# A change to a kernel

A Trainium2 kernel in Tile. Each change is traced through the code before it is run; then its result is given, and at the end why.

## The inputs

From the reference program:

~~~python
D_MODEL = 1024
BATCH = 1
SEQ = 512
DEPTH = 2
GRID_W = 64
CTX_LEN = 256
N_EVEN = (DEPTH + 1) // 2
N_ODD = DEPTH // 2
NA_HEADS = 8
HEAD_DIM = D_MODEL // (2 * NA_HEADS)
NA_WIDTH = NA_HEADS * HEAD_DIM
NA_WIN_H = 8
NA_WIN_W = 16
SC_WIDTH = D_MODEL - NA_WIDTH
SC_CONV = 3
HY_WIDTH = D_MODEL // 2
HY_ORDER = 2
HY_SHORT = 3
HY_BANDS = 16
HY_EMB = 1 + 2 * HY_BANDS
HY_FFN = 64
HY_TARGET = 1e-2
HY_FAST = 0.3
HY_SLOW = 1.5
HY_MAX_DECAY = math.log(HY_TARGET) / HY_FAST
HY_MIN_DECAY = math.log(HY_TARGET) / HY_SLOW
CF_WIDTH = D_MODEL - HY_WIDTH
CF_CONV_WIDTH = 31
EVEN_IN = 3 * NA_WIDTH + 3 * SC_WIDTH
ODD_IN = 3 * HY_WIDTH + 2 * CF_WIDTH
N_GROUPS = 4
EXPERTS_PER_GROUP = 4
N_EXPERTS = N_GROUPS * EXPERTS_PER_GROUP
TOP_K = 2
D_EXPERT = D_MODEL // 4
RMS_EPS = 1e-6
LN_EPS = 1e-5
NEG_INF = -1e30
kernel_name = 'hybrid_natten_hyena_conformer_hmoe_dit'
~~~

The reference program's inputs, by name, type and shape:

~~~text
x: float32 [1, 512, 1024]
c: float32 [1, 1024]
ctx: float32 [1, 256, 1024]
c_ctx: float32 [1024]
ada_w: float32 [2, 1024, 6144]
ada_b: float32 [2, 6144]
norm1_g: float32 [2, 1024]
norm2_g: float32 [2, 1024]
w_in_even: float32 [1, 1024, 3072]
qn_g: float32 [1, 64]
kn_g: float32 [1, 64]
na_rpb: float32 [1, 8, 15, 31]
sc_conv_w: float32 [1, 3, 512]
w_in_odd: float32 [1, 1024, 2560]
hy_short_w: float32 [1, 3, 1536]
hy_w1: float32 [1, 33, 64]
hy_b1: float32 [1, 64]
hy_w2: float32 [1, 64, 64]
hy_b2: float32 [1, 64]
hy_w3: float32 [1, 64, 2048]
hy_freq: float32 [1, 2, 64]
hy_bias: float32 [1, 2, 512]
cf_conv_w: float32 [1, 31, 512]
cf_conv_b: float32 [1, 512]
cf_ln_g: float32 [1, 512]
cf_ln_b: float32 [1, 512]
w_out: float32 [2, 1024, 1024]
moe_w_group: float32 [2, 1024, 4]
moe_b_group: float32 [2, 4]
moe_w_router: float32 [2, 1024, 16]
moe_b_router: float32 [2, 16]
moe_w_gate: float32 [2, 16, 1024, 256]
moe_w_up: float32 [2, 16, 1024, 256]
moe_w_down: float32 [2, 16, 256, 1024]
~~~

## The kernel

This version passes the check below. Parts that the changes do not touch are left out, as marked.

~~~python
import math
from contextlib import ExitStack
import numpy as np
import concourse.bass as bass
import concourse.tile as tile
from concourse import mybir
F32 = mybir.dt.float32
F32R = mybir.dt.float32r
F16 = mybir.dt.float16
I32 = mybir.dt.int32
AF = mybir.ActivationFunctionType
ALU = mybir.AluOpType
AX = mybir.AxisListType
PSUM = bass.MemoryType.PSUM
DRAM = bass.MemoryType.DRAM
RMS_EPS = 1e-6
LN_EPS = 1e-5
WIN0 = (0, 64, 192, 256)
PAT = (0, 1, 1, 2)
PRE = [1.1, 1.1, 0.6]
PLO = (0, 0)
# ... lines 22 to 28 stand in the diff
CX = [2, 4]
NXS = (0, 1)
LF = 2
RG = [2, 4]
KS = 4
UA = 0
HMS = [[3], [3]]
HW = 512
XE = [2, 2]
HB = [2, 2]
LA = [1, 1]
EH = [9, 9]
FX = [1, 1]
XB = [1, 1]
XO = [1, 0]
FW = [0.5, 0]
GD = 0
DE = [[], []]
PB = (4, 2, 2)
SX = 1
FB = 4
FC = 0
LATEST = 1
SB = 2
QC = 0
FE = 0
FU = [[0, 1, 3, 4, 5, 6, 7, 8, 9, 10, 11, 12, 13, 14, 15], [1, 2, 3, 5, 6, 8, 9, 10, 11, 12, 13, 15, 16]]
PM = 1
PU = [[], []]
# ... lines 58 to 62 left out
class Build:
# ... lines 64 to 78 left out
    def pool(self, st, name, bufs=1, **kw):
        return st.enter_context(self.tc.tile_pool(name=name, bufs=bufs, **kw))
    def setup(self, st):
        nc, A = self.nc, self.A
        self.cp = self.pool(st, "cp")
        self.rawp = self.pool(st, "raw", 5)
# ... lines 85 to 87 left out
        self.ps = self.pool(st, "ps", 2, space=PSUM)
# ... lines 89 to 110 left out
        return self.ps.tile([128, 512], F32, tag="mm", name="mm", bufs=PB[0])
    def trt(self):
        return self.ps.tile([128, 512], F32, tag="tr", name="tr", bufs=PB[1])
    def sct(self):
        return self.ps.tile([128, 512], F32, tag="sc", name="sc", bufs=PB[2])
    def raw_load(self, src):
        raw = self.rawp.tile([128, 1024], F32, tag="raw", name="raw")
        self.nc.sync.dma_start(raw, src)
        return raw
# ... lines 120 to 127 left out
    def chunk(self, w, c0, us=range(4)):
        res = []
        for u in us:
            raw = self.raw_load(w[c0 // 512, u])
            res.append(self.split(raw.rearrange("p (k c) -> p k c", k=2)))
        return res
    def mm3(self, ps, lh, ll, rh, rl, first, last):
        nc = self.nc
        nc.tensor.matmul(ps, lh, rh, start=first, stop=False)
        nc.tensor.matmul(ps, lh, rl, start=False, stop=False)
        return nc.tensor.matmul(ps, ll, rh, start=False, stop=last)
    def proj_tok(self, uh, ul, W, t, ks=range(8), at=8, mid=None):
        ps = self.mmt()
        with ExitStack() as st:
            for n, k in enumerate(ks):
                if n == at:
                    st.enter_context(self.tc.issue_after(mid().ins))
                wh, wl = W[k // 2]
                sl = slice(t * 128, t * 128 + 128)
                self.mm3(ps, uh[k][:, sl], ul[k][:, sl], wh[:, k % 2, :], wl[:, k % 2, :], k == ks[0], k == ks[-1])
        return ps
    def proj_ch(self, uh, ul, w, c0, lo_engine=None):
        v3 = lambda r: r.rearrange("p (k c) -> p k c", k=8)
        raw = self.raw_load(w[c0 // 128])
        wh, wl = self.split(v3(raw), lo_engine)
        ps = self.mmt()
        for k in range(8):
            self.last_mm = self.mm3(ps, wh[:, k, :], wl[:, k, :], uh[k], ul[k], k == 0, k == 7)
# ... lines 156 to 177 left out
    def ada(self, l, j):
        nc, A = self.nc, self.A
        bias = self.ada_bias(l, j)
        ps = self.mmt()
        for k in range(8):
            raws = []
            for h in range(2):
                raws.append(self.spare.pop(0) if self.spare else self.rawp.tile([128, 1024], F32, tag="raw", name="raw"))
                if self.spare:
                    self.spare.append(raws[-1])
# ... lines 188 to 194 left out
    def ada_sums(self, l, j):
        nc, A = self.nc, self.A
        bias = self.ada_bias(l, j)
        for h in range(2):
            acc = self.ep2.tile([128, 1024], F32, tag="adaacc", name="adaacc", bufs=1)
            c0 = j * 2048 + h * 1024
            for k in range(8):
                if l and j:
                    raw = self.wp.tile([128, 1024], F32, tag=("whi", "wlo")[k % 2], name="adaw")
                else:
                    raw = self.spare.pop(0)
                    self.spare.append(raw)
                nc.sync.dma_start(raw, A["ada_w"][l, k * 128:k * 128 + 128, c0:c0 + 1024])
                if k == 0:
                    nc.vector.tensor_scalar(acc, raw, self.cT[:, k, 0:1], None, op0=ALU.mult)
                else:
                    nc.vector.scalar_tensor_tensor(acc, raw, self.cT[:, k, 0:1], acc, op0=ALU.mult, op1=ALU.add)
# ... lines 212 to 215 left out
            with self.tc.issue_after(self.last_mm.ins) if l else ExitStack():
                for g in (2 * h, 2 * h + 1):
                    nc.tensor.matmul(ps[32 * g:32 * g + 32, :], self.onec.to_broadcast([128, 32]), acc[:, (g % 2) * 512:(g % 2) * 512 + 512],
# ... lines 219 to 229 left out
    def ada_done(self, l, j, ps, bias):
        nc, A = self.nc, self.A
        rows = bias
        nc.vector.tensor_tensor(rows, ps, bias, op=ALU.add)
        if j == 0:
            self.gain_rows(A["norm1_g"], l, 64, rows)
        elif j == 2:
            self.gain_rows(A["norm2_g"], l, 0, rows)
        nc.sync.dma_start(self.adad[l][j], rows[0:128:32, :])
# ... lines 239 to 242 left out
    def ada_first(self, i0, n, srcs, raws):
        nc = self.nc
        w = 128 * n
        for src, raw in zip(srcs, raws):
            self.ada_load = nc.sync.dma_start(raw, src)
        yield
        ps = self.sct()
# ... lines 250 to 253 left out
        rows = self.ep2.tile([128, 512], F32, tag="adar", name="adaq", bufs=1)
        nc.scalar.copy(rows[:, 0:w], ps[:, 0:w])
        pt = self.sct()
        for s in range(2):
            for c in range(n):
                nc.tensor.matmul(pt[:, 2 * (n * s + c):2 * (n * s + c) + 2], rows[:, c * 128:c * 128 + 128],
                                 self.sel2[:, s, :], start=True, stop=True)
        cols = self.cols[0]
        for s in range(2):
            i = 8 * s + i0
            nc.vector.tensor_tensor(cols[:, i:i + n, :], pt[:, 2 * n * s:2 * n * s + 2 * n].rearrange("p (a b) -> p a b", b=2),
                                    self.adc[:, i:i + n, None].to_broadcast([128, n, 2]), op=ALU.add)
        nc.vector.scalar_tensor_tensor(cols[:, i:i + n, :], cols[:, i:i + n, :], 1.0,
                                       self.adc[:, 16 + i0:16 + i0 + n, None].to_broadcast([128, n, 2]),
                                       op0=ALU.add, op1=ALU.mult)
    def gain_rows(self, src, l, p0, rows):
# ... lines 270 to 273 left out
        nc.vector.scalar_tensor_tensor(rows[p0:p0 + 64], rows[p0:p0 + 64], 1.0, g[p0:p0 + 64],
                                       op0=ALU.add, op1=ALU.mult)
    def bcast(self, l, i, o):
        src = self.adad[l][i // 2][2 * (i % 2):2 * (i % 2) + 2, :].rearrange("a b -> (a b)")
        self.nc.gpsimd.dma_start(o, src.rearrange("(o n) -> o n", o=1).to_broadcast([128, 1024]))
# ... lines 279 to 285 left out
    def u_tiles(self, n, name):
        kk = 16 // n
        ts = [[self.bp.tile([128, kk, 128 * n], F32R, tag="b8", name=name) for _ in range(2)] for _ in range(8 // kk)]
        return [[ts[k // kk][i][:, k % kk, :] for k in range(8)] for i in range(2)]
    def u_T(self, tiles, cols, i, hs, ls, ks, grid=False):
        nc = self.nc
        w = 128 * len(tiles)
        for k in ks:
            ps = self.trt()
# ... lines 295 to 305 left out
    def head_norm(self, ps, dst):
# ... lines 307 to 312 left out
        nc.vector.tensor_tensor(dst.rearrange("p (h d) -> p h d", d=64), ps.rearrange("p (h d) -> p h d", d=64),
                                r[:, :, None].to_broadcast([128, 8, 64]), op=ALU.mult)
# ... lines 315 to 320 left out
    def even(self, st):
# ... lines 322 to 346 left out
        W = self.chunk(we, 512, (0,))
# ... lines 348 to 354 left out
        def context(q):
            if q == CX[0]:
                for t in range(2):
                    with self.tc.issue_after(self.ada_load.ins):
# ... lines 359 to 363 left out
        for n, ks in enumerate(steps):
            if ks:
# ... lines 366 to 369 left out
                if n < 3:
                    with self.tc.issue_after(self.ada_load.ins):
                        W += self.chunk(we, 512, (n + 1,))
                self.u_T(xs, self.cols[0], 0, uh, ul, ks)
            if n:
                context(n - 1)
                for k in steps[n - 1]:
                    for t in range(4):
                        sl = slice(t * 128, t * 128 + 128)
                        self.mm3(pk[t], uh[k][:, sl], ul[k][:, sl], W[k // 2][0][:, k % 2, :], W[k // 2][1][:, k % 2, :],
# ... lines 380 to 383 left out
        with self.tc.issue_after(self.ada_load.ins):
# ... lines 385 to 396 left out
        W = WV
# ... lines 398 to 405 left out
        W = self.chunk(we, 0)
# ... lines 407 to 409 left out
        def rel_bias(c):
            for i, b in enumerate(bias[2 * (c % 2):2 * (c % 2) + 2]):
                nc.gpsimd.dma_start(b[:, 0:3, :], A["rpb"][2 * c + i])
                b4 = b[:, 0:3, :].rearrange("p a (k r) -> p a k r", r=8)
                nc.gpsimd.tensor_tensor(b4, b4, mask[:, :, :, None].to_broadcast([128, 3, 32, 8]), op=ALU.add)
        def prep(c):
# ... lines 416 to 419 left out
            for n0, tiles in ((0, kn[0:4]), (512, kn[4:6])):
                pt = self.mmt() if PM else self.trt()
                w = 128 * len(tiles)
                for t, x in enumerate(tiles):
                    nc.tensor.transpose(pt[:, t * 128:t * 128 + 128], x[:, sl], self.ident)
                for i in range(2):
                    r = slice(64 * i, 64 * i + 64)
                    nc.scalar.activation(ks[0:64, i, n0:n0 + w], pt[r, :w], AF.Copy, scale=gq[r, 1:2])
                    nc.vector.scalar_tensor_tensor(ks[64:128, i, n0:n0 + w], pt[r, :w], gq[r, 1:2],
                                                   ks[0:64, i, n0:n0 + w], op0=ALU.mult, op1=ALU.subtract)
            pt = self.mmt() if PM else self.trt()
            for t in range(4):
                nc.tensor.transpose(pt[:, t * 128:t * 128 + 128], qn[t][:, sl], self.ident)
            for i in range(2):
                r = slice(64 * i, 64 * i + 64)
                for h in (slice(0, 64), slice(64, 128)):
                    nc.scalar.activation(qs[h, i, 0, :], pt[r, :], AF.Copy, scale=gq[r, 0:1])
                nc.vector.scalar_tensor_tensor(qs[0:64, i, 1, :], pt[r, :], gq[r, 0:1], qs[0:64, i, 0, :],
# ... lines 438 to 477 left out
        def scores(qk, j, zs):
            qs, ks, bs = qk
            pes = []
            for i in range(2):
# ... lines 482 to 486 left out
                pt = PAT[j]
                bsl = bs[i][:, pt:4:3 - pt, :]
                t = next(turn)
# ... lines 490 to 495 left out
                pes.append(pe)
            return pes
        def values(c, j, pes, pv):
            pts = []
            for i, pe in enumerate(pes):
                tp = self.trt()
# ... lines 502 to 508 left out
                pts.append(pT)
            for bl in range(4):
                for i in range(2):
                    h = 2 * c + i
                    v = vblk[j][bl] if bl < 2 else vt[:, 2 + bl, :]
                    nc.tensor.matmul(pv[64 * i:64 * i + 64, j * 128:j * 128 + 128], v[:, h * 64:h * 64 + 64],
                                     pts[i][:, bl, :], start=(bl == 0), stop=(bl == 3))
        ya = [self.bp.tile([128, 4, 512], F32R, tag="b8", name="ya") for _ in range(2)]
        zsum = lambda: ep2.tile([128, 8], F32, tag="z", name="z", bufs=2)
        zs, turn = [zsum()], iter(("pe", "pe", "pe", "pe", "gb", "gc") * 6)
        pes = [scores(qk, 0, zs[0]), scores(qk, 1, zs[0])]
        for n in range(16):
            c, j = n // 4, n % 4
            if j == 0:
                pv = self.mmt()
            if j == 1 and c < 3:
                qk2 = prep(c + 1)
            if j == 2 and c < 3:
                qk = qk2
                zs.append(zsum())
                if c < 2:
                    rel_bias(c + 2)
            if n < 14:
                pes.append(scores(qk, (j + 2) % 4, zs[-1]))
# ... lines 533 to 537 left out
            values(c, j, pes.pop(0), pv)
            if j == 3:
# ... lines 540 to 542 left out
                for m in range(8):
                    i, q = m % 2, slice(m // 2 * 128, m // 2 * 128 + 128)
                    nc.tensor.matmul(zb[64 * i:64 * i + 64, q], z[:, m:m + 1].to_broadcast([128, 64]), self.ident,
# ... lines 546 to 548 left out
                nc.vector.tensor_tensor(y, pv, y, op=ALU.mult)
# ... lines 550 to 553 left out
    def fwd_dft(self, D, se, sd, dst, pool):
# ... lines 555 to 557 left out
        for c, s in enumerate((se, sd)):
# ... lines 559 to 572 left out
            else:
                self.defer.append(sums)
# ... lines 575 to 593 left out
    def filters(self, pool):
# ... lines 595 to 599 left out
        for h in range(2):
            dl = self.fp.tile([128, 512], F32, tag="f2", bufs=2, name="delta")
            nc.gpsimd.dma_start(dl[:, 0:256], self.A["delta"][0:1, h * 256:h * 256 + 256].to_broadcast([128, 256]))
# ... lines 603 to 606 left out
    def taps(self, o, h, decay):
# ... lines 608 to 615 left out
        wh, wl = self.seq(3, F32R), self.fp.tile([64, 512], F32R, name="wl", tag="tacc", bufs=1)
        nc.scalar.copy(wh, sd)
        nc.vector.tensor_tensor(wl, sd[0:64], wh[0:64], op=ALU.subtract)
# ... lines 619 to 622 left out
        for r in range(4):
            ps = self.sct()
            nc.tensor.matmul(ps, hv[:, r, :], wh, start=True, stop=False)
            nc.tensor.matmul(ps, hv[0:64, r, :], wl, start=False, stop=True)
            nc.vector.tensor_tensor(ed[:, r], ps.rearrange("p (a b) -> p a b", a=2),
                                    decay[r // 2][:, r % 2, None, :].to_broadcast([128, 2, 256]), op=ALU.mult)
# ... lines 629 to 635 left out
        ps = self.sct()
# ... lines 637 to 686 left out
    def long_conv(self, D, Di, src, T, A_, yout):
        nc = self.nc
        ur = self.odd2.tile([128, 4, 256], F32, tag="ur", name="ur", bufs=1)
        for j in range(2):
            pt = self.trt()
            for r in range(4):
                nc.tensor.transpose(pt[:, r * 128:r * 128 + 128], src[j][:, r * 128:r * 128 + 128], self.ident)
            nc.scalar.copy(ur[:, :, j * 128:j * 128 + 128], pt.rearrange("p (r c) -> p r c", r=4))
# ... lines 695 to 725 left out
        nc.vector.tensor_tensor(sg, ps, sg, op=ALU.mult)
# ... lines 727 to 740 left out
    def odd(self, st):
# ... lines 742 to 756 left out
        def P(c):
# ... lines 758 to 760 left out
        def hyena(i, dst, s):
            self.short_conv(P(i * 512 + s * 128), hsw, 4 * i + s, dst[:, s, :])
        def conf(s):
            sg = self.odd2.tile([128, 512], F32, tag="sg", name="sg", bufs=1)
            nc.scalar.activation(sg, P(2048 + s * 128), AF.Sigmoid)
            ca[s] = self.conformer(s, P(1536 + s * 128), sg, cf, wide)
# ... lines 767 to 785 left out
        def norm():
# ... lines 787 to 789 left out
            for s in range(4):
                nc.tensor.matmul(mu, self.onec.to_broadcast([128, 128]), ca[s], start=(s == 0), stop=(s == 3))
# ... lines 792 to 800 left out
            for t in range(4):
                nc.tensor.matmul(rs[:, t * 128:t * 128 + 128], r[:, t:t + 1].to_broadcast([128, 128]), self.ident,
# ... lines 803 to 837 left out
    def rows(self, x, l, t):
        return x.rearrange("(r c) d -> c r d", r=8)[16 * t:16 * t + 16] if l else x[t * 128:t * 128 + 128, :]
    def mid(self, st, l):
        nc, A = self.nc, self.A
        mp = self.pool(st, f"mid{l}")
        m2 = self.pool(st, f"midb{l}", 2)
        self.layer = l
        self.mr = self.pool(st, f"mr{l}", MR[l])
        xsrc = A["x_p"] if l == 0 else self.xd
        gb, xr = [], []
        def residual():
            for t in range(4):
                if not XB[l]:
                    xr.append(self.mr.tile([128, 1024], F32, tag="mr", name=f"xr{t}"))
                else:
                    if t % 2 == 0:
                        two = self.bp.tile([128, 2, 1024], F32, tag="b8", name="xr")
                    xr.append(two[:, t % 2, :])
                nc.sync.dma_start(xr[t], xsrc[t * 128:t * 128 + 128, :])
        for i in range(4):
# ... lines 858 to 861 left out
            gb.append(two[:, i % 2, :])
# ... lines 863 to 867 left out
        nc.gpsimd.dma_start(cst, A["br"][l:l + 1, :].to_broadcast([128, 20]))
# ... lines 869 to 873 left out
        pc = self.trt()
        for k in range(8):
            nc.tensor.matmul(pc[:, 0:20], ab[:, 1, k:k + 1].to_broadcast([128, 128]), wr[:, k, :],
# ... lines 877 to 879 left out
        nc.vector.tensor_tensor(wa, wr, ab[:, 0, :, None].to_broadcast([128, 8, 20]), op=ALU.mult)
# ... lines 881 to 887 left out
        slot = lambda: mp.tile([128, 1024], F32, tag="xe", name="xe", bufs=XE[l])
        def scaled(t):
# ... lines 890 to 892 left out
            hm = slot() if t > 1 else m2.tile([128, 1024], F32, tag="hm", name="hm", bufs=HB[l])
            for h in (slice(0, 512), slice(512, 1024)):
                (nc.vector if t in HMA[l] else nc.gpsimd).tensor_tensor(hm[:, h], xr[t][:, h], a2b[:, h], op=ALU.mult)
            nc.gpsimd.tensor_tensor(r, ss[:, t, 0:1], self.mhalf[:, 0:1], op=ALU.pow)
            return hm
        def hmt(t, hm):
            r = rr[:, t, :]
            if t in HMD[l]:
                self.last = nc.vector.scalar_tensor_tensor(hm, hm, r, b2b, op0=ALU.mult, op1=ALU.add)
            elif t in HMS[l]:
                h, g = slice(0, HW), slice(HW, 1024)
                self.last = nc.vector.scalar_tensor_tensor(hm[:, h], hm[:, h], r, b2b[:, h], op0=ALU.mult, op1=ALU.add)
                self.lastT = nc.scalar.activation(hm[:, g], hm[:, g], AF.Copy, scale=r)
                nc.gpsimd.tensor_tensor(hm[:, g], hm[:, g], b2b[:, g], op=ALU.add)
            else:
                nc.scalar.activation(hm, hm, AF.Copy, scale=r)
                self.last = nc.gpsimd.tensor_tensor(hm, hm, b2b, op=ALU.add)
            nc.sync.dma_start(self.rows(self.hd[l], l, t), hm)
            if SX == 1:
                nc.sync.dma_start(self.rows(self.dst[l], l, t), xr[t])
        def evac(n, t, ps):
            sl = slice(n * 512, n * 512 + 512)
            nc.vector.tensor_tensor(ps, ps, g1b[:, sl], op=ALU.mult)
            nc.vector.tensor_tensor(xr[t][:, sl], xr[t][:, sl], ps, op=ALU.add)
            junk = self.wk.tile([128, 512], F32, tag="t2", name="junk")
            nc.scalar.activation(junk, xr[t][:, sl], AF.Square, accum_out=ss[:, t, n:n + 1])
        def turned(n, t):
            pt = self.trt()
            for k in range(4):
                i = nc.tensor.transpose(pt[:, k * 128:k * 128 + 128],
                                        xr[t][:, (4 * n + k) * 128:(4 * n + k) * 128 + 128], self.ident)
            xT[n, t] = self.wk.tile([128, 4, 128], F32, tag="t2", name="xT")
            self.lastT = nc.scalar.copy(xT[n, t].rearrange("p a b -> p (a b)"), pt)
            return i
        def logits(n, t):
            if n and t == 3:
                self.lp3 = self.mmt()
            lp = self.lp3[:, 0:20] if n and t == 3 else lps[:, (4 * n + t) * 20:(4 * n + t) * 20 + 20]
            for k in range(4):
                i = nc.tensor.matmul(lp, xT[n, t][:, k, :], wa[:, 4 * n + k, :], start=(k == 0), stop=(k == 3))
            return i
        def tiles(g, mid=None):
# ... lines 935 to 941 stand in the diff
                with self.tc.issue_after(after.ins) if after else ExitStack():
                    ps = self.proj_tok(self.yh, self.yl, W, t, (4, 5, 6, 7, 0, 1, 2, 3) if l else range(8),
                                       KS if wait else 8, lambda: turned(*wait))
                if wait:
                    after = logits(*wait)
                evac(n, t, ps)
                if n == 1 or t == 3:
                    wait = (n, t)
                else:
                    turned(n, t)
                    logits(n, t)
                if n == 0:
                    self.tick(FW[0])
                    continue
                self.tick(FW[1])
                if t == 3:
                    turned(n, t)
# ... lines 959 to 985 stand in the diff
            with self.tc.issue_after(self.fetched.ins) if e >= EH[l] else ExitStack():
# ... lines 987 to 993 stand in the diff
        for b in range(nb):
            with self.tc.issue_after(self.routed.ins), self.tc.issue_after(self.lastT.ins), self.tc.issue_after(self.fetch0.ins):
                self.tick(FILT[1] if b >= FB else FC)
            e = b
            if b == 16:
# ... lines 999 to 1009 stand in the diff
                late()
            def late(a=(part, load, g2b, sel("gi", b), sel("wt", b), [i - 6 * b for i in PU[l]], [i - 2 * b for i in DE[l]])):
                self.down(l, m2, *a)
        late()
        if LF == 0:
            self.drain()
        fetch(17)
        self.extra_blocks(l, m2, rows[16], g2b, R)
        if LF == 1:
            self.drain()
        if l == 0:
            xr = [self.mr.tile([128, 1024], F32, tag="mr", name=f"xr{t}") for t in range(4)]
            for t in range(4):
                nc.sync.dma_start(xr[t], self.xd[t * 128:t * 128 + 128, :])
            xn = self.unit_rms(xr, [slot() if t % 2 else m2.tile([128, 1024], F32, tag="hm", name="xn", bufs=HB[l]) for t in range(4)], True)
            self.uh, self.ul = self.u_tiles(4, "u1")
            self.defer = []
            self.drain()
            self.ada1 = (None for j in (1, 2) for _ in self.ada_sums(1, j))
            for _ in range(UA):
                next(self.ada1)
            self.early_proj(xn, A["w_in_odd"], FIRST)
            for f in self.defer:
# ... lines 1033 to 1035 left out
    def early_proj(self, xn, w, cs):
        with self.tc.issue_after(self.scaled.ins):
            W = [self.split(self.raw_load(w[c // 128]).rearrange("p (k c) -> p k c", k=8)) for c in cs]
        pss = [self.mmt() for _ in cs]
        self.pre = dict(zip(cs, pss))
        for n in range(9):
            if n < 8:
                self.u_T(xn, self.cols[1], 0, self.uh, self.ul, (n,), grid=True)
            if n:
                k = n - 1
                for (wh, wl), ps in zip(W, pss):
                    self.mm3(ps, wh[:, k, :], wl[:, k, :], self.uh[k], self.ul[k], k == 0, k == 7)
    def drain(self):
        for _ in self.fill:
            pass
    def extra_blocks(self, l, m2, xe, g2b, R):
        nc, nx, xi = self.nc, R["nx"], R["xi"]
        SP, DVE = mybir.EngineType.SP, mybir.EngineType.DVE
        def others():
            with self.tc.If(nx > 1):
                with self.tc.For_i(1, nx, 1) as i:
                    e = nc.values_load(xi[0:1, bass.ds(i + 1, 1)], engines=[SP], min_val=0, max_val=15)
                    gi = m2.tile([128, 1], I32, name="gix")
                    wt = m2.tile([128, 1], F32, name="wtx")
                    nc.vector.tensor_copy(gi, R["gi"][:, bass.ds(i + 16, 1)])
                    nc.vector.tensor_copy(wt, R["wt"][:, bass.ds(i + 16, 1)])
                    self.expert(l, m2, xe, g2b, gi, gi, wt, e)
        if NXS[l]:
            others()
            return
        with self.tc.If(nx > 0):
            xt = self.turn(xe, True, m2)
            e = nc.values_load(xi[0:1, 1:2], engines=[SP], min_val=0, max_val=15)
            self.ffn(l, m2, xt, g2b, R["gi"][:, 16:17], R["wt"][:, 16:17], e)
            others()
    def route_setup(self, pool, l):
# ... lines 1072 to 1078 stand in the diff
        self.lim, self.limc, self.rest = K[:, 72:75], K[:, 75:78], K[:, 78:94]
    def route_tables(self, pool):
        f = lambda sh, n, dt=F32: pool.tile(sh, dt, name=n)
        self.lg, self.rk = f([128, 4, 20], "lg"), f([128, 20, 4], "rank")
        self.first, self.two = f([128, 20, 4], "first"), f([128, 20, 4], "two")
# ... lines 1084 to 1089 stand in the diff
            self.marks = []
            self.rps = self.sct()
            self.at0 = self.wk.tile([128, 8, 128], F16, tag="t2", name="at0")
        tt, stt = nc.vector.tensor_tensor, nc.vector.scalar_tensor_tensor
        n, ts, gs, ps = t1 - t0, slice(t0, t1), slice(5 * t0, 5 * t1), slice(2 * t0, 2 * t1)
        lg, rk, first, two, M, O, P = self.lg, self.rk[:, gs], self.first[:, gs], self.two[:, gs], self.M, self.O, self.P
        s20, s204, s444 = [128, 5 * n, 4], [128, 5 * n, 4, 4], [128, n, 4, 4]
        for t in range(t0, t1):
            stt(lg[:, t, :], lg0[:, t, :], rr[:, t, :], cst, op0=ALU.mult, op1=ALU.add)
            lp = lps[:, 20 * t:20 * t + 20] if t < 3 else self.lp3[:, 0:20]
            stt(lg[:, t, :], lp, rr[:, t, :], lg[:, t, :], op0=ALU.mult, op1=ALU.add)
        if mid:
            mid()
        v = lg.rearrange("p t (g e) -> p (t g) e", g=5)[:, gs]
        w = lambda sh, n: self.wk.tile(sh, F32, tag="t2", name=n)
        ge, dd = w(s204, "ge"), w(s204, "dd")
        tt(ge, v[:, :, None, :].to_broadcast(s204), v[:, :, :, None].to_broadcast(s204), op=ALU.is_ge)
        tt(ge, ge, self.before[:, None, :, :].to_broadcast(s204), op=ALU.mult)
        tt(dd, ge, ge.rearrange("p a i j -> p a j i"), op=ALU.subtract)
        nc.vector.tensor_reduce(rk, dd, op=ALU.add, axis=AX.X)
        tt(two, rk, self.two4[:, None, :].to_broadcast(s20), op=ALU.is_lt)
        tt(first, rk, self.best[:, None, :].to_broadcast(s20), op=ALU.is_equal)
        pick = lambda x, i, m: x.rearrange("p (t g) e -> p t g e", g=5)[:, :, i:i + m, :]
        og = pick(first, 0, 1)[:, :, 0, :, None].to_broadcast(s444)
        tt(M[:, ts].rearrange("p t (g e) -> p t g e", g=4), pick(two, 1, 4), og, op=ALU.mult)
        tt(O[:, ts, 0].rearrange("p t (g e) -> p t g e", g=4), pick(first, 1, 4), og, op=ALU.mult)
        tt(O[:, ts, 1], M[:, ts], O[:, ts, 0], op=ALU.subtract)
        pp = (self.rps if t0 == 0 else self.mmt())[:, 0:64]
        for t in range(t0, t1):
            for u in range(t + 1):
                nc.tensor.matmul(pp[:, 16 * t:16 * t + 16], self.tri[:, int(u < t), :], M[:, u, :],
                                 start=(u == 0), stop=(u == t))
        tt(self.rv0[:, ps], O[:, ts].rearrange("p t k e -> p (t k) e"),
           self.tokv[:, ps, None].to_broadcast([128, 2 * n, 16]), op=ALU.mult)
# ... lines 1124 to 1131 stand in the diff
        nc = self.nc
        nc.vector.tensor_scalar(df, pv, 0.5, 8192.0, op0=ALU.is_lt, op1=ALU.mult)
        return nc.vector.scalar_tensor_tensor(gi, pv, -1.0, df, op0=ALU.add, op1=ALU.add)
    def route(self, pool, m2):
        nc = self.nc
        f = lambda sh, n, dt=F32: pool.tile(sh, dt, name=n)
        w = lambda sh, n: self.wk.tile(sh, F32, tag="t2", name=n)
        tt = nc.vector.tensor_tensor
        s44, s816 = [128, 4, 4], [128, 4, 2, 16]
        s8 = lambda n: [128, 8, n]
        fl = lambda x: x.rearrange("p a b -> p (a b)")[:, :, None]
# ... lines 1143 to 1149 stand in the diff
        oh, bl, cs = self.wk.tile(s8(128), F16, tag="t2", name="oh16"), f(s8(24), "bl"), f([128, 16], "cs")
        def more():
            for u in range(4):
                nc.tensor.matmul(cn, self.tri[:, 1, :], M[:, u, :], start=(u == 0), stop=(u == 3))
            c3, xb, c1 = f([128, 16, 3], "c3"), f([128, 16], "xb"), f([128, 16], "c1")
            tt(c3, cn[:, :, None].to_broadcast([128, 16, 3]), self.limc[:, None, :].to_broadcast([128, 16, 3]), op=ALU.is_gt)
            nc.vector.tensor_reduce(xb, c3, op=ALU.add, axis=AX.X)
            q, p3 = f([128, 4, 2], "q"), f(s8(3), "p3")
            vb, e1, sl = f([128, 4, 2], "vb"), f([128, 4, 2], "ex1"), f([128, 4, 2], "slot", F16)
            nc.vector.tensor_tensor_scan(cs, xb, xb, 0.0, op0=ALU.add, op1=ALU.bypass)
            tt(c1, self.rest, xb, op=ALU.subtract)
            tt(p3, fl(P).to_broadcast(s8(3)), self.lim[:, None, :].to_broadcast(s8(3)), op=ALU.is_gt)
            tt(c1, c1, cs, op=ALU.add)
            nc.vector.tensor_reduce(q.rearrange("p a b -> p (a b)"), p3, op=ALU.add, axis=AX.X)
            tt(tmp, O, c1[:, None, None, :].to_broadcast(s816), op=ALU.mult)
            nc.vector.scalar_tensor_tensor(sl, q, -128.0, P, op0=ALU.mult, op1=ALU.add)
            nc.vector.tensor_reduce(vb, tmp, op=ALU.add, axis=AX.X)
            tt(oh, self.tri[:, 2:3, :].to_broadcast(s8(128)), fl(sl).to_broadcast(s8(128)), op=ALU.is_equal)
            tt(vb, vb, q, op=ALU.add)
            tt(tmp, O, self.iota16[:, None, None, :].to_broadcast(s816), op=ALU.mult)
            nc.vector.scalar_tensor_tensor(vb, q, 0.5, vb, op0=ALU.is_gt, op1=ALU.mult)
            nc.vector.tensor_reduce(e1, tmp, op=ALU.add, axis=AX.X)
            tt(vb, vb, e1, op=ALU.add)
            rv = f(s8(8), "rv16", F16)
            tt(bl, self.iota24[:, None, :].to_broadcast(s8(24)), fl(vb).to_broadcast(s8(24)), op=ALU.is_equal)
            tt(rv, bl[:, :, 16:24], self.tokv[:, :, None].to_broadcast(s8(8)), op=ALU.mult)
            for i in range(8):
                nc.tensor.matmul(pv[:, 16:24], oh[:, i, :], rv[:, i, :], start=(i == 0), stop=(i == 7))
            self.slots(pv[:, 16:24], df[:, 16:24], gi[:, 16:24])
        def weights():
# ... lines 1180 to 1182 left out
            tt(tmp, O, lg[:, :, None, 4:20].to_broadcast(s816), op=ALU.mult)
            nc.vector.tensor_reduce(mk, tmp, op=ALU.add, axis=AX.X)
            nc.vector.tensor_reduce(gm, G, op=ALU.max, axis=AX.X)
            tt(d, mk[:, :, 1], mk[:, :, 0], op=ALU.subtract)
            tt(eg, G, gm[:, :, None].to_broadcast(s44), op=ALU.subtract)
# ... lines 1188 to 1192 left out
            tt(wt[:, :, 1], wt[:, :, 0], d, op=ALU.mult)
            tt(bl, bl, fl(wt).to_broadcast(s8(24)), op=ALU.mult)
            o32 = m2.tile([128, 8, 128], F32, tag="hm", name="oh32", bufs=HB[self.layer])
            nc.scalar.copy(o32.rearrange("p a b -> p (a b)"), oh.rearrange("p a b -> p (a b)"))
            for i in range(8):
                nc.tensor.matmul(pv[:, 24:48], o32[:, i, :], bl[:, i, :], start=(i == 0), stop=(i == 7))
            nc.vector.tensor_copy(sw, pv[:, 24:48])
        return dict(more=more, gi=gi, wt=sw, cs=cs, weights=weights)
    def extra_list(self, pool, R):
        nc = self.nc
        f = lambda sh, n, dt=F32: pool.tile(sh, dt, name=n)
        cs = R["cs"][0:1, :]
        xi, xf, xc = f([1, 8], "xi", I32), f([1, 8], "xf"), f([1, 7, 16], "xc")
        nc.vector.tensor_copy(xf[:, 0:1], cs[:, 15:16])
        nc.vector.tensor_tensor(xc, cs[:, None, :].to_broadcast([1, 7, 16]),
                                self.iota24[0:1, 0:7, None].to_broadcast([1, 7, 16]), op=ALU.is_le)
        nc.vector.tensor_reduce(xf[:, 1:8], xc, op=ALU.add, axis=AX.X)
        nc.vector.tensor_scalar(xf[:, 1:8], xf[:, 1:8], 15.0, None, op0=ALU.min)
        nc.vector.tensor_copy(xi, xf)
        R["nx"] = nc.values_load(xi[0:1, 0:1], min_val=0, max_val=7)
        R["xi"] = xi
    def expert(self, l, m2, xe, g2b, gi, di, wt, e):
        return self.ffn(l, m2, self.gather(l, m2, xe, gi), g2b, di, wt, e)
    def gather(self, l, m2, xe, gi, full=True):
        nc = self.nc
        self.fetch(l, xe, gi)
        return self.turn(xe, full, m2)
# ... lines 1220 to 1232 stand in the diff
            nc.scalar.copy(hi, pt[:, 0:n * 128])
            if n < 4:
                nc.scalar.copy(xf.rearrange("p a b -> p (a b)"), pt[:, 256:512])
            nc.vector.tensor_tensor(xt[:, 1, 4 * h:4 * h + n, :].rearrange("p a b -> p (a b)"), pt[:, 0:n * 128], hi,
                                    op=ALU.subtract)
        return xt, xf
    def ffn_weights(self, l, e, early=False, after=None, ring=False):
        nc, A = self.nc, self.A
        src = A["moe"][l][e] if isinstance(e, int) else A["moe"][l][bass.ds(e, 1)].rearrange("o i p c -> (o i) p c")
        where = RING[l] if ring else "rrrrrr" if not isinstance(e, int) else PF[l][e] if e < len(PF[l]) else RING[l]
        for i in range(6):
            if where[i] == "b" and not early:
                yield self.early[l, e, i]
                continue
            if (where[i] == "b") != early:
                continue
            if where[i] == "m":
                raw = self.mr.tile([128, 1024], F32, tag="mr", name="mr")
            elif where[i] == "r":
                raw = self.rawp.tile([128, 1024], F32, tag="raw", name="raw")
            else:
                if i % 2 == 0:
                    two = self.bp.tile([128, 2, 1024], F32, tag="b8", name="dw")
                raw = self.early[l, e, i] = two[:, i % 2, :]
            with self.tc.issue_after(after.ins) if after else ExitStack():
                nc.sync.dma_start(raw, src[i])
            yield raw
    def ffn(self, l, m2, xt, g2b, di, wt, e):
        load = self.ffn_weights(l, e)
        return self.down(l, m2, self.gate_up(m2, xt, load, True), load, g2b, di, wt)
    def gate_up(self, m2, xt, load, full, pool=(), mid=None):
        nc = self.nc
        xt, xf = xt
        ps = self.mmt()
        for u in range(4):
            if u == 2 and mid:
                mid()
# ... lines 1270 to 1281 stand in the diff
        pt = self.trt()
        for k in range(2):
            nc.tensor.transpose(pt[:, k * 128:k * 128 + 128], a[:, k * 128:k * 128 + 128], self.ident)
        at = m2.tile([128, 2, 2, 128], F32R, tag="at", name="at")
        hi = at[:, 0].rearrange("p a b -> p (a b)")
        nc.scalar.copy(hi, pt[:, 0:256])
        nc.vector.tensor_tensor(at[:, 1].rearrange("p a b -> p (a b)"), pt[:, 0:256], hi, op=ALU.subtract)
        return at
    def down(self, l, m2, at, load, g2b, di, wt, pool=(), ev=()):
        nc = self.nc
        dw = [self.split(raw, nc.gpsimd if 4 + k in pool else None) for k, raw in enumerate(load)]
        o = m2.tile([128, 1024], F32, tag="hm", name="eo", bufs=HB[l])
        for n in range(2):
            ps = self.mmt()
            sl = slice(n * 512, n * 512 + 512)
            for k in range(2):
                self.mm3(ps, at[:, 0, k, :], at[:, 1, k, :], dw[k][0][:, sl], dw[k][1][:, sl], k == 0, k == 1)
            if n in ev:
                nc.scalar.activation(o[:, sl], ps, AF.Copy, scale=wt)
                nc.gpsimd.tensor_tensor(o[:, sl], o[:, sl], g2b[:, sl], op=ALU.mult)
            else:
                nc.vector.scalar_tensor_tensor(o[:, sl], ps, wt, g2b[:, sl], op0=ALU.mult, op1=ALU.mult)
        nc.gpsimd.indirect_dma_start(out=self.dst[l][:, :], out_offset=bass.IndirectOffsetOnAxis(ap=di, axis=0),
                                     in_=o, in_offset=None, bounds_check=511, oob_is_err=False, compute_op=ALU.add)
def lay(i):
# ... lines 1307 to 1324 left out
    qr = np.arange(8)
    pat = []
    for base, w0 in ((0, 0), (16, 8), (48, 32)):
        dc = np.clip((w0 + np.arange(32))[None, :] - (base + np.arange(16))[:, None], -15, 15) + 15
        dr = np.arange(8)[None, :] - qr[:, None] + 7
        b = g["na_rpb"][0][:, dr[None, :, None, :], dc[:, None, :, None]]
        pat.append(b.reshape(8, 128, 256))
# ... lines 1332 to 1345 left out
    wx = np.zeros((4, 4, 32, 8, 4, 32), np.float32)
# ... lines 1347 to 1356 left out
def consts():
    d = {}
    k = np.zeros((128, 104), np.float32)
    k[:, 0:24] = np.arange(24)
    k[:, 24:40] = np.arange(16)
    k[:, 40:48] = np.arange(8) // 2 * 128 + np.arange(128)[:, None] + 1
    k[:, 96:104] = np.arange(8) // 2 * 16 + np.arange(128)[:, None] // 8 + np.arange(128)[:, None] % 8 * 64 + 1
    k[:, 48:64] = (np.arange(4)[None, :] < np.arange(4)[:, None]).reshape(16)
    k[:, 64:68] = np.arange(4) - 3
    k[:, 68:72] = np.arange(4) - 1.5
    k[:, 72:75] = [127.5, 255.5, 383.5]
    k[:, 75:78] = [128.5, 256.5, 384.5]
    k[:, 78:94] = 15 - np.arange(16)
    d["rk"] = k
    f32 = np.float32
    t = np.linspace(0.0, 1.0, 512, dtype=f32)
    w = (f32(2.0 * math.pi) * np.arange(512, dtype=f32) / f32(512)).astype(f32)
    bands = np.linspace(1e-4, 15, 16, dtype=f32)
    bw = (bands[:, None] * w[None, :]).astype(f32)
    d["zT"] = np.concatenate([t[None], np.cos(bw), -np.sin(bw)]).astype(f32)
    d["tcol"] = np.ascontiguousarray(-t.reshape(128, 4))
    d["delta"] = np.abs(np.linspace(math.log(1e-2) / 1.5, math.log(1e-2) / 0.3, 512, dtype=f32))[None]
    th = 2.0 * math.pi * (np.arange(128) + 0.5) / 1024.0
    n = 4 * np.arange(128)[:, None] + np.arange(4)[None, :]
    ang = n[:, :, None] * th
# ... lines 1382 to 1391 stand in the diff
    for a in range(4):
        s2[32 * a, a // 2, 0] = 1
        s2[32 * a + 1, a // 2, 1] = 1
    d["sel2"] = s2
    m = []
    for base, w0 in ((0, 0), (16, 8), (48, 32)):
        qc = base + np.arange(16)
        kc = w0 + np.arange(32)
        start = np.clip(qc - 8, 0, 48)
        ok = (kc[None, :] >= start[:, None]) & (kc[None, :] < start[:, None] + 16)
        v = np.where(ok, 0.0, -1e30).astype(np.float32)
        m.append(np.repeat(v, 8, axis=0))
    d["mask"] = np.ascontiguousarray(np.stack(m, axis=1))
    return d
def kernel(**inputs):
    import concourse.bacc as bacc
    from concourse.bass_utils import run_bass_kernel_spmd
    nc = bacc.Bacc("TRN2", target_bir_lowering=False, num_devices=1)
    arrays, aps = {}, {}
    for name, a in {**consts(), **lay(inputs)}.items():
        arrays[f"in_{name}"] = a
        aps[name] = nc.dram_tensor(f"in_{name}", a.shape, mybir.dt.from_np(a.dtype), kind="ExternalInput").ap()
    out = nc.dram_tensor("out_0", (512, 1024), F32, kind="ExternalOutput").ap()
    with tile.TileContext(nc, schedule_with_timeline_sim=True) as tc:
# ... lines 1416 to 1418 left out
~~~

## The check

Each version is built for the chip and then run in the instruction-level simulator with its race detector on. The run must end, and the outputs must be finite and agree with the reference within bounds. A version can fail by a data race, a semaphore race, a deadlock, NaN or inf, wrong values, a read of memory that it has not written, or a refusal by the build. The simulator fills memory that was never written with NaN and refuses most reads of bytes that still belong to an earlier tile. Tile gives a tile its slot at its first write; tiles of one tag take their slots in the order in which the code first writes them, while other ready work may be reordered; a deadlock over slots is found when the kernel is built. The race detector takes semaphore waits and drains, with what follows from them, as order. Queue order serves between TensorE's matmuls and transposes, except in the row-tile case below; on another engine it does not order a compute instruction's write after an earlier compute instruction's read, whatever the distance. It also counts as data races, when nothing orders them, two engines on one PSUM bank and 32-partition quadrant, reads included; two matmuls from different row tiles of one tiling mode into one bank and quadrant; and two Pool instructions in which different Q7 cores both read or both write the same 16 partitions, the cores being counted from each operand's start partition. A wait on an engine's compute instruction covers its earlier compute instructions. Most reads of SBUF or PSUM bytes last written under another tensor's name are refused, padding included.

## Change 1, to the kernel above

~~~diff
--- before.py
+++ after.py
@@ -22,7 +22,7 @@
 HMD = [[1, 2], [0, 1]]
 HMA = [[], [0, 1, 2]]
 FILT = [3.4, 1.9]
-MR = (4, 12)
+MR = (4, 11)
 RING = ['rrmmrr', 'rrrmrr']
 PF = [['rrrrmm', 'rrrrbb'], ['rrrrrr', 'mmrrbb', 'mmbbbb']]
 DFTM = 1
@@ -935,7 +935,7 @@
             if g in RG:
                 self.route_tiles(lps[:, 80:160], lg0, rr, cst, max([0] + done), g, mid)
                 done.append(g)
-        xT, wait, after = {}, None, None
+        xT, wait, after, hms = {}, None, None, []
         for n in range(2):
             W = self.W0 if l == 0 and n == 0 else self.chunk(A["w_out"][l], n * 512)
             for t in range(4):
@@ -959,27 +959,38 @@
                 if t == 0:
                     nc.vector.tensor_copy(lg0.rearrange("p a b -> p (a b)"), lps[:, 0:80])
                 hm = scaled(t)
+                hms.append(hm)
                 if t < 3:
                     hmt(t, hm)
                     tiles(t)
         with self.tc.issue_after(self.summed.ins):
             self.marks[0]()
-        logits(*wait)
+        i = logits(*wait)
+        pts = [self.trt() for h in range(2)]
+        def first(ts, after):
+            with self.tc.issue_after(after.ins):
+                for k in range(8):
+                    for t in ts:
+                        i = nc.tensor.matmul(pts[k // 4][:, k % 4 * 128:k % 4 * 128 + 128], hms[t][:, k * 128:k * 128 + 128],
+                                             self.P0[:, t, :], start=(t == 0 and k % 4 == 0), stop=(t == 3 and k % 4 == 3))
+            return i
+        first((0, 1), i)
         tiles(4, lambda: hmt(3, hm))
         for t in range(4 if SX == 2 else 0):
             nc.sync.dma_start(self.rows(self.dst[l], l, t), xr[t])
         R = self.route(mp, m2)
         for t in range(4 if SX == 3 else 0):
             nc.sync.dma_start(self.rows(self.dst[l], l, t), xr[t])
-        late = None
+        late = nxt = None
         sel = lambda n, b: R[n][:, b:b + 1]
         with self.tc.issue_after(self.routed.ins):
-            rows = []
+            rows = [None]
+            first((2, 3), self.placed)
             def fetch(n):
                 while len(rows) < min(n, 17):
                     rows.append(slot())
                     self.fetch(l, rows[-1], sel("gi", len(rows) - 1))
-            fetch(FX[l])
+            fetch(2)
         self.fetch0 = self.fetched
         self.early = {}
         for e in range(len(PF[l])):
@@ -987,7 +998,7 @@
                 for _ in self.ffn_weights(l, e, True):
                     pass
         with self.tc.issue_after(self.routed.ins):
-            xt = self.turn(rows[0], 0 in FU[l], m2)
+            xt = self.turn(None, 0 in FU[l], m2, pts)
             R["more"]()
             R["weights"]()
         nb = 16 + NXS[l]
@@ -999,11 +1010,13 @@
                 e = nc.values_load(R["xi"][0:1, 1:2], engines=[mybir.EngineType.SP], min_val=0, max_val=15)
             load = self.ffn_weights(l, e, after=self.fetch0 if b >= EH[l] else None, ring=b == 16)
             fetch(b + 1 + LA[l])
-            if b < nb - 1:
+            if 0 < b < nb - 1:
                 nxt = self.turn(rows[b + 1], b + 1 in FU[l], m2)
             with self.tc.issue_after(self.routed.ins) if b == 0 else ExitStack(), self.tc.issue_after(self.lastT.ins):
                 part, xt = self.gate_up(m2, xt, load, b in FU[l], [i - 6 * b for i in PU[l]], late if b == nb - 1 else None), nxt
             if b == 0:
+                with self.tc.issue_after(self.gated.ins):
+                    xt = nxt = self.turn(rows[1], 1 in FU[l], m2)
                 with self.tc.issue_after(self.routed.ins):
                     self.extra_list(mp, R)
             if late and b < nb - 1:
@@ -1072,7 +1085,7 @@
         nc, A = self.nc, self.A
         K = pool.tile([128, 104], F32, name="rk")
         nc.gpsimd.dma_start(K, A["rk"])
-        self.tri = pool.tile([128, 3, 128], F16, name="tri")
+        self.tri = pool.tile([128, 4, 128], F16, name="tri")
         nc.gpsimd.dma_start(self.tri, A["tri"])
         self.iota24, self.iota16, self.tokv = K[:, 0:24], K[:, 24:40], K[:, 96 * l:96 * l + 8] if l else K[:, 40:48]
         self.before, self.best, self.two4 = K[:, 48:64].rearrange("p (a b) -> p a b", a=4), K[:, 64:68], K[:, 68:72]
@@ -1084,6 +1097,7 @@
         self.M, self.O, self.P = f([128, 4, 16], "M", F16), f([128, 4, 2, 16], "oh"), f([128, 4, 2], "P")
         self.rv0 = f([128, 8, 16], "rv0", F16)
         self.rtmp = f([128, 4, 2, 16], "rtmp")
+        self.q0, self.P0 = f([128, 4], "q0"), f([128, 4, 128], "P0")
     def route_tiles(self, lps, lg0, rr, cst, t0, t1, mid=None):
         nc = self.nc
         if t0 == 0:
@@ -1124,8 +1138,13 @@
         tt(self.rtmp[:, ts], O[:, ts], pp.rearrange("p (t o e) -> p t o e", t=4, o=1)[:, ts].to_broadcast([128, n, 2, 16]),
            op=ALU.mult)
         nc.vector.tensor_reduce(P[:, ts], self.rtmp[:, ts], op=ALU.add, axis=AX.X)
-        self.marks.append(lambda: tt(self.at0[:, ps], self.tri[:, 2:3, :].to_broadcast([128, 2 * n, 128]),
-                                     P.rearrange("p a b -> p (a b)")[:, ps, None].to_broadcast([128, 2 * n, 128]), op=ALU.is_equal))
+        stt(self.q0[:, ts], pp.rearrange("p (t e) -> p t e", t=4)[:, ts, 0], 1.0, M[:, ts, 0], op0=ALU.add, op1=ALU.mult)
+        def mark():
+            tt(self.at0[:, ps], self.tri[:, 2:3, :].to_broadcast([128, 2 * n, 128]),
+               P.rearrange("p a b -> p (a b)")[:, ps, None].to_broadcast([128, 2 * n, 128]), op=ALU.is_equal)
+            tt(self.P0[:, ts], self.tri[:, 3:4, :].to_broadcast([128, n, 128]), self.q0[:, ts, None].to_broadcast([128, n, 128]),
+               op=ALU.is_equal)
+        self.marks.append(mark)
         if t0:
             self.marks[-1]()
     def slots(self, pv, df, gi):
@@ -1143,7 +1162,7 @@
         lg, M, O, P, tmp = self.lg, self.M, self.O, self.P, self.rtmp
         cn, pv = self.rps[:, 64:80], self.rps[:, 128:192]
         for i in range(8):
-            nc.tensor.matmul(pv[:, 0:16], self.at0[:, i, :], self.rv0[:, i, :], start=(i == 0), stop=(i == 7))
+            self.placed = nc.tensor.matmul(pv[:, 0:16], self.at0[:, i, :], self.rv0[:, i, :], start=(i == 0), stop=(i == 7))
         df = f([128, 24], "df")
         sw, gi = f([128, 24], "sw"), f([128, 24], "gi", I32)
         self.routed = self.slots(pv[:, 0:16], df[:, 0:16], gi[:, 0:16])
@@ -1220,13 +1239,13 @@
     def fetch(self, l, xe, gi):
         self.fetched = self.nc.gpsimd.indirect_dma_start(out=xe, out_offset=None, in_=self.hd[l][:, :],
                                                          in_offset=bass.IndirectOffsetOnAxis(ap=gi, axis=0), bounds_check=511, oob_is_err=False)
-    def turn(self, xe, full, m2):
+    def turn(self, xe, full, m2, pts=None):
         nc = self.nc
         xt = self.bp.tile([128, 2, 6 if full else 8, 128], F32R, tag="b8", name="xt")
         xf = m2.tile([128, 2, 128], F32, tag="xf", name="xf") if full else None
         for h in range(2):
-            pt = self.trt()
-            for k in range(4):
+            pt = pts[h] if pts else self.trt()
+            for k in range(0 if pts else 4):
                 nc.tensor.transpose(pt[:, k * 128:k * 128 + 128], xe[:, (4 * h + k) * 128:(4 * h + k) * 128 + 128], self.ident)
             n = 4 - 2 * (full and h)
             hi = xt[:, 0, 4 * h:4 * h + n, :].rearrange("p a b -> p (a b)")
@@ -1270,12 +1289,12 @@
             raw = next(load).rearrange("p (k c) -> p k c", k=2)
             if full and u == 3:
                 for k in range(2):
-                    nc.tensor.matmul(ps, xf[:, k, :], raw[:, k, :], start=False, stop=(k == 1))
+                    self.gated = nc.tensor.matmul(ps, xf[:, k, :], raw[:, k, :], start=False, stop=(k == 1))
                 continue
             wh, wl = self.split(raw, nc.gpsimd if u in pool else None)
             for k in range(2):
-                self.mm3(ps, xt[:, 0, 2 * u + k, :], xt[:, 1, 2 * u + k, :], wh[:, k, :], wl[:, k, :],
-                         u == 0 and k == 0, u == 3 and k == 1)
+                self.gated = self.mm3(ps, xt[:, 0, 2 * u + k, :], xt[:, 1, 2 * u + k, :], wh[:, k, :], wl[:, k, :],
+                                      u == 0 and k == 0, u == 3 and k == 1)
         a = m2.tile([128, 256], F32, tag="act", name="act")
         nc.scalar.activation(a, ps[:, 0:256], AF.Silu)
         nc.vector.tensor_tensor(a, a, ps[:, 256:512], op=ALU.mult)
@@ -1382,10 +1401,11 @@
     cs, sn = np.cos(ang), np.sin(ang)
     d["dft"] = np.concatenate([cs, -sn, -cs[:, 1:3], sn[:, 2:4]], axis=1).astype(f32)
     d["idft"] = np.ascontiguousarray(np.stack([cs, -sn], axis=2).transpose(3, 1, 2, 0) / 512.0).astype(f32)
-    t = np.zeros((128, 3, 128), np.float16)
+    t = np.zeros((128, 4, 128), np.float16)
     t[:, 0, :] = np.arange(128)[:, None] < np.arange(128)[None, :]
     t[:, 1, :] = 1
     t[:, 2, :] = np.arange(128)
+    t[:, 3, :] = np.arange(128) + 1
     d["tri"] = t
     d["ident"] = np.eye(128, dtype=np.float32)
     s2 = np.zeros((128, 2, 2), np.float32)
~~~

### Trace

1. Hunks, in order.
- `MR` for layer 1: 12 to 11 slots of tag "mr" (4 KiB each).
- `mid`: a list `hms`; two "tr" PSUM tiles `pts`; `first`, which multiplies `hms[t]` by `P0`; `rows = [None]`; `fetch(2)`; `nxt = None`.
- `turn(None, ..., pts)` for block 0.
- Loop: for b = 0 the turn of `rows[1]` moves behind `gate_up`.
- `tri`: 3 planes to 4. New tiles `q0` [128,4] and `P0` [128,4,128] F32.
- `route_tiles`: a `q0` instruction, and `mark` writes `P0`.
- `self.placed` and `self.gated` keep matmul handles. `turn` takes `pts`.
- `consts`: plane 3 is `arange + 1`.

2. Does `P0` select the right token? `pp[:, 16t+e]` sums `tri[:,1]` (ones) against M for u < t and `tri[:,0]` (k < m) for u = t, which is the exclusive rank of a token in expert e. `q0` is (rank + 1)·M for expert 0. A token of another expert gets 0, which matches none of 1..128. Rank 0 gives 1 and matches column 0; rank 127 gives 128 and matches column 127; rank 128 gives 129 and matches nothing. The old path compares `arange(128)` with P, where P is the same rank, so slot s names the same token for `gi` and `wt`. 128 is exact in F16.

3. Does layer 1 change the token order? `hm` row p of tile t is stored through `self.rows`, and `tokv` takes K[:, 96:104], p // 8 + p % 8 · 64 + 16t + 1. `P0` is indexed by (p, t), so `hms[t]` and `P0[:, t]` speak of the same token without any address. This closes the question.

4. Who writes `P0` before it is read? `RG = [2, 4]`, so `route_tiles` runs with t0, t1 = 0, 2 and then 2, 4. The first call appends `mark`, bound to its own `ts` and `n` = 2; `self.marks[0]()` stands before `first((0, 1), i)`. The second call runs its mark at once under `if t0:`, inside `tiles(4, ...)`, before `first((2, 3), self.placed)`. All four planes are written, each before its reader. `q0[:, ts]` is written just ahead of either mark in code. `tri` plane 3 comes by the one DMA whose source is now (128, 4, 128) as well.

5. Are the new operands legal? The `q0` instruction has one PSUM input (`pp` at stride 16), one F16 SBUF input and an F32 SBUF output. The Trainium skill allows one PSUM tensor input on VectorE. In the second call `pp` is an `mmt` tile in which only columns 32..63 are written; `[:, ts, 0]` with ts = 2:4 reads columns 32 and 48. M's column 0 is written by the tt over `pick(two, 1, 4)`. `P0` compares F16 with F32, as `at0` does, into F32. The matmul operands are F32 with F32: 128 stationary columns, 128 moving columns, output one quarter of a bank.

6. Are the `hms` values final when read? `hmt(t, hm)` rewrites `hm` in place for t = 0, 1, 2 within the loop. For t = 3 it is `mid` of `tiles(4, ...)`, and `route_tiles` calls `mid()` there. `first((2, 3))` comes after. `first((0, 1))` reads only tiles 0 and 1, already done.

7. Is the accumulation in `pts` sound? In bank `pts[0]` the order is k=0,t=0 with start; k=0,t=1; k=1,t=0 without start, and so on. By the Trainium skill's PSUM page, start clears the bits of the whole bank over the written quadrants, here all four. k=1,t=0 then meets clear bits in columns 128..255 and overwrites, and t=1 adds. No later start falls in this bank, so k=0 keeps its sum. `pts[1]` starts at k=4,t=0 likewise. `first((2, 3))` has start False everywhere and adds; stop comes at t=3, k%4=3. All columns hold written data. Each bank has its own tile, and all writers are full 128-row matmuls, so no other row tile enters.

8. Can other TensorE work disturb the open groups? Matmuls into `rps`, `mmt` and `lp3` go to other tiles and so to other banks, by Tile's slots. `issue_after(i.ins)` and `issue_after(self.placed.ins)` only hold back the new matmuls. The final matmul of one part is followed by the next part in queue order, which serves on TensorE.

9. Do the two "tr" slots deadlock? `PB[1]` = 2, and both are held from `first((0, 1))` until `turn(None, ...)` copies them out. The earlier "tr" tiles of `turned` in `mid` are copied out by `nc.scalar.copy` before. Between, `tiles(4)` and `route` take `mmt` and `wk`, not `trt`; no `tick` is printed there. A fill generator that kept a "tr" tile across a yield would matter; the printed filter code takes `sct`, and the rest of it is left out. After the turn, the order is gate_up's `pt` for block 0, then the two of `turn(rows[1])`. Both slots are free by then, and no reader of `pts` needs a later tile.

10. Do "hm" and "xe" slots deadlock? `hm` for t = 0, 1 takes the two "hm" slots; the next "hm" tile is `o32` in `R["weights"]()`, after `first((0, 1))`. `hm` for t = 2, 3 takes the two "xe" slots; `rows[1]` needs the slot of t = 2, freed by its `hd` store and by `first((2, 3))`, which the code writes before `fetch(2)`. Those matmuls wait on `placed`, `P0` and `hmt(3)`, none of which needs the fetch. The edge on `routed` (VectorE) does not touch TensorE instructions. No cycle arises.

11. Do the row indices fit? `rows = [None]`, `fetch(2)` appends one with `sel("gi", 1)`. b=0: `fetch(2)` does nothing. b=1: `fetch(3)` adds `rows[2]`, and the turn reads `rows[2]`. b=7: `fetch(9)` adds `rows[8]`, then turned. b=15: `fetch(17)` adds `rows[16]` with gi 16, after `R["more"]()`; layer 1 turns it there, layer 0 passes it to `extra_blocks`. `rows[0]` has no remaining printed reader. Rows skipped for out-of-bounds indices keep the slot's old bytes: `rows[1]` inherits the slot of hm t = 2 and `rows[2]` that of t = 3, both fully written. Empty block-0 slots are now zero, which is finite, and their scatter is skipped by index.

12. Does the block-0 rotation hold? At b=0 the right side evaluates `nxt` = None, then `xt = nxt = self.turn(rows[1], ...)` replaces it before b=1. `self.gated` is set in every branch of u = 3. Layer 0 has 0 in `FU`, so `xf` is filled from columns 256..511 of `pts[1]`; layer 1 lacks 0, so n = 4 and `xf` is None, and gate_up takes the `mm3` branch. Block 0 loads only "r" and "m" tiles, so the order xt0, xt1 in "b8" is unchanged.

13. Do space and the "mr" ring fit? Additions are 256 + 2048 + 16 bytes before padding. Layer 1 gives back 4096. Layer 0 grows about 2.3 KiB, and its total cannot be formed from what is printed. In layer 1, `PF` and `RING` take "m" tiles in order, each freed by its split or, at u = 3 of a block in `FU`, by the matmuls that read `raw`; 11 slots only shorten the lead.

14. Does `fetch0` change any order badly? It is now the fetch of `rows[1]`, on Pool, waiting for `first((2, 3))`. Pool work that this needs (`hmt(3)`) stands before it in code. Ticks issued after it add only an edge forward.

15. Weighing: no certain fault was found. The riskiest new access is the accumulation into `pts` across two separated groups of matmuls; `start=(t == 0 and k % 4 == 0)` closes it. What remains are the unseen space of layer 0 and an unseen "tr" user. The forecast is a pass.

Verdict before the run: it passes the check (chance of passing: 85 in 100).

### Result

The version passed the check. It also gave the right result on a Trainium2 chip.

## Why change 1 passed

A near version was refused by the build:

~~~text
ValueError: Not enough space for pool "mr1" with 48 kb per partition, max_allocated=0 in MemoryType.SB. There was 46.4375 kb per partition left
  Pool allocated at kernel.py:80
  line 1436, in kernel: Build(tc, aps, out).run()
  line 67, in run: with ExitStack() as st:
~~~

From that version to this one:

~~~diff
--- before.py
+++ after.py
@@ -23,5 +23,5 @@
 HMA = [[], [0, 1, 2]]
 FILT = [3.4, 1.9]
-MR = (4, 12)
+MR = (4, 11)
 RING = ['rrmmrr', 'rrrmrr']
 PF = [['rrrrmm', 'rrrrbb'], ['rrrrrr', 'mmrrbb', 'mmbbbb']]
@@ -973,5 +973,5 @@
                     for t in ts:
                         i = nc.tensor.matmul(pts[k // 4][:, k % 4 * 128:k % 4 * 128 + 128], hms[t][:, k * 128:k * 128 + 128],
-                                             self.P0[:, t, :], start=(t == 0), stop=(t == 3))
+                                             self.P0[:, t, :], start=(t == 0 and k % 4 == 0), stop=(t == 3 and k % 4 == 3))
             return i
         first((0, 1), i)
~~~

The place that the message reports is SBUF in layer 1. The near version, with `MR = (4, 12)`, was refused for pool "mr1": 12 slots of 128 × 1024 F32, 4 KiB per partition each, need 48 KiB, and the message gives 46.4375 KiB left, 1.5625 KiB short. `MR = (4, 11)` asks for 44 KiB and leaves 2.4375 KiB at that point. The rule comes from the message. The change adds 256 bytes for the fourth `tri` plane, 2048 for `P0` and 16 for `q0`, 2320 unpadded, less than the 4096 given back.

A second difference was never reached by that run. With `start=(t == 0)`, k = 1 clears the has_written bits of the whole bank after k = 0 has summed tiles 0 and 1. `first((2, 3))` would then find clear bits for k = 0, 1 and 2 of each bank and overwrite those partial sums; k = 3, the last to start, would keep its own. This is from the Trainium skill's PSUM page, and is not run. Here `start=(t == 0 and k % 4 == 0)` starts each bank once; later quarters meet clear bits, overwrite, and keep what stands beside them.

The trace in hindsight. The forecast was right. Step 7 decided it: it walked `pts[0]` through k = 0 and k = 1 and closed the open-group risk with the single start per bank. Step 13 counted the growth (256 + 2048 + 16 = 2320 bytes) and the 4096 returned in layer 1, which closes that layer; it did not see that twelve slots would have been refused. Step 9 rested on left-out filter code for other "tr" users, and step 13 left layer 0's total open; the pass settles both doubts for the build and this run.

To carry over. When several column groups of one PSUM bank over the same quadrants stay open and are accumulated in two separate passes, check that only the first matmul in the bank over those quadrants has start. When tiles are added near a full SBUF, set their bytes per partition against what a smaller ring gives back.
